# A change to a kernel

A Trainium2 kernel in raw Bass. Each change is traced through the code before it is run; then its result is given, and at the end why.

## The inputs

From the reference program:

~~~python
D_MODEL = 1024
BATCH = 1
SEQ = 256
DEPTH = 2
CHUNK = 64
N_A_LAYERS = DEPTH // 2
N_B_LAYERS = DEPTH - N_A_LAYERS
EPS = 1e-6
MA_HEADS = 8
MA_QK = 64
MA_V = D_MODEL // MA_HEADS
MA_CONV = 4
MA_QK_COLS = 2 * MA_HEADS * MA_QK
MA_PROJ = MA_QK_COLS + 2 * D_MODEL + 2 * MA_HEADS
SB_HEADS = 16
SB_DIM = D_MODEL // SB_HEADS
SB_BLOCK = 128
PEER_HEADS = 8
PEER_NKEYS = 128
PEER_EXPERTS = PEER_NKEYS * PEER_NKEYS
PEER_QDIM = 256
PEER_TOPK = 16
PEER_BLOCK = 128
PLE_DIM = 256
N_MIXERS = 2
D_FF = 2816
FFN_HALF = 0.5
MLA_HEADS = 16
MLA_Q_RANK = 512
MLA_KV_RANK = 256
MLA_NOPE = 64
MLA_ROPE = 32
MLA_V = 64
ROPE_THETA = 10000.0
FOX_HEADS = 16
FOX_HEAD_DIM = 64
Q_BLOCK = 128
N_MLA_LAYERS = (DEPTH + N_MIXERS - 1) // N_MIXERS
N_FOX_LAYERS = DEPTH // N_MIXERS
_drawn_inputs = setup_inputs
def setup_inputs(seed=0):
    out = dict(first_inputs(seed))
    for name, value in second_inputs(seed + 1).items():
        if name != "x":
            out[name + "_2"] = value
    return out
def setup_inputs(seed=0):
    import zlib
    import numpy as np
    out = dict(_drawn_inputs(seed))
    spreads = {}
    factors = {'ada_b': 3.315,
     'norm_mix_g': 6.409,
     'norm_ffn_g': 4.495,
     'ma_hnorm_g': 7.991,
     'kv_ada_b': 8.0,
     'kv_norm_g': 8.0,
     'k_norm_g': 8.0,
     'sb_q_norm_g': 8.0,
     'mla_g_q_lat_2': 3.612,
     'mla_g_qn_2': 3.76,
     'mla_g_kn_2': 3.477,
     'fox_g_qn_2': 3.949,
     'fox_g_kn_2': 3.056,
     'g_ple_2': 5.648}
    for name, (base, spread) in spreads.items():
        noise = np.random.default_rng([zlib.crc32(name.encode()), seed]).standard_normal(out[name].shape)
        drawn = base * np.exp(spread * noise) if base else spread * noise
        out[name] = __import__('jax').numpy.asarray(drawn.astype(out[name].dtype))
    for name, factor in factors.items():
        out[name] = (out[name] * factor).astype(out[name].dtype)
    return out
~~~

## The kernel

This version passes the check below. Parts that the changes do not touch are left out, as marked.

~~~python
import math
from contextlib import ExitStack
import numpy as np
import concourse.bass as bass
from concourse import mybir
F32 = mybir.dt.float32
F32R = mybir.dt.float32r
I32 = mybir.dt.int32
U32 = mybir.dt.uint32
ALU = mybir.AluOpType
ACT = mybir.ActivationFunctionType
AX = mybir.AxisListType
P = 128
S = 256
NT = S // P
D = 1024
KD = D // P
# ... lines 18 to 25 left out
FF = 2816
FB = FF // P
# ... lines 28 to 40 left out
def build(nc, d):
    ctx = ExitStack()
    with ctx:
        def sb(name, shape, dt=F32):
            return ctx.enter_context(nc.sbuf_tensor("sb_" + name, shape, dt))
        def sem(name):
            return ctx.enter_context(nc.semaphore(name))
        X = sb("x", [P, NT, D])
        H = sb("h", [P, NT, D])
# ... lines 50 to 55 stand in the diff
        W = sb("w", [P, RING, UNIT])
        WL = nc.alloc_sbuf_tensor_at("sb_w_lo", [P, RING, UNIT], F32R, offset=w_at)
        wh_at = nc.sbuf_base
        WH = sb("w_hi", [P, RING, UNIT], F32R)
        WHF = nc.alloc_sbuf_tensor_at("sb_w_hi_whole", [P, RING * UNIT], F32, offset=wh_at)
        GATE0 = WHF[:, 5 * UNIT:6 * UNIT]
        KVMOD = sb("kvmod", [P, 2 * D])
        warm = sb("warm", [P, TW], F32R)
        groups_sum = sb("groups_sum", [P, P])
        own_column = sb("own_column", [P, 32, 32])
        ident = sb("ident", [P, P])
        ones = sb("ones", [P, P])
        after = sb("after", [P, P])
        never = sb("never", [P, P])
        upto = sb("upto", [P, P])
        causal = sb("causal", [P, S])
        zrow = sb("zrow", [P, TW], F32R)
        iota16 = sb("iota16", [P, 16])
        eps = sb("eps", [P, 1])
        ccol = sb("ccol", [P, KD])
        ss = sb("ss", [P, 64])
        rms = sb("rms", [P, 64])
        rs = sb("rs", [P, 64])
        unread = sb("unread", [P, 1])
        small = sb("small", [P, 256])
        bias8 = sb("bias8", [16, 2])
        bias16 = sb("bias16", [16, 1])
        posi = sb("posi", [P, NT], I32)
        rs_row = sb("rs_row", [P, S])
        gain_cols = sb("gain_cols", [P, 108])
        eps_of = sb("eps_of", [P, 2])
        tok_sum = sb("tok_sum", [P, 6])
        tok_rms = sb("tok_rms", [P, 6])
        tok_rs = sb("tok_rs", [P, 6])
        rope_int = sb("rope_int", [P, NT * ROPE // 2], I32)
        r_freq_own = sb("rope_freq", [P, ROPE // 2])
        ARENA = 18432
        arena_at = nc.sbuf_base
        A = sb("arena", [P, ARENA])
        AR = nc.alloc_sbuf_tensor_at("sb_arena_r", [P, ARENA], F32R, offset=arena_at)
        PS = ctx.enter_context(nc.psum_tensor("ps", [P, 8, TW], F32))
        def part(start, *shape, of=None):
            n = int(np.prod(shape))
            assert start + n <= ARENA, (start, shape)
            v = (A if of is None else of)[:, start:start + n]
            if len(shape) == 2:
                v = v.rearrange("p (a b) -> p a b", b=shape[1])
            elif len(shape) == 3:
                v = v.rearrange("p (a b c) -> p a b c", b=shape[1], c=shape[2])
            elif len(shape) == 4:
                v = v.rearrange("p (a b c e) -> p a b c e", b=shape[1], c=shape[2], e=shape[3])
            return v
# ... lines 108 to 127 left out
        def linear(name, kc, tiles, width, out, fetch=None, root=None, soft=False, x=XT, of=None):
# ... lines 129 to 136 left out
        def prep(*parts_, soft=True, row=False, of_x=True):
            parts_ = [dict(src=src, chunks=chunks, gain=sum(n for _, n in column_gains[:k]), xt=xt, root=root)
# ... lines 139 to 141 left out
        def model_prep(gain, soft=True, row=False):
            prep((lambda t: X[:, t, :], KD, gain, 0, 0), soft=soft, row=row)
# ... lines 144 to 162 left out
        linear("ma_w_vo", KD, 4, TW, lambda t, j: ("copy by ACT", m_v[:, t, 4 * j:4 * j + 4, 0:MV]) if j < 2
# ... lines 164 to 168 left out
        turn([(lambda t, k: m_h[:, t, k * P:(k + 1) * P], KD, P, XT)])
        linear("ma_w_out", KD, 2, TW, residual(mod(2)), soft=True)
# ... lines 171 to 179 left out
        def embed(i):
# ... lines 181 to 183 left out
            linear(f"ple_gate{i}", KD, 2, TW, lambda t, j: ("sigmoid", e_g[:, t, j * TW:(j + 1) * TW]),
# ... lines 185 to 196 left out
        linear("mla_w_in", KD, 2, 400, copy_to(a_z, 400), root=0, soft=True)
# ... lines 198 to 204 left out
        linear("mla_w_o", KD, 2, TW, residual(None), soft=True)
# ... lines 206 to 218 left out
        linear("fox_w_o", KD, 2, TW, residual(None), soft=True)
# ... lines 220 to 230 left out
        unit_used = sem("unit_used")
        hi_ready = sem("hi_ready")
        lo_ready = sem("lo_ready")
        names = ["bank_ready", "bank_free0", "bank_free1", "rms_ready", "h_ready", "sq_ready", "sum_ready", "scaled_ready",
                 "turned", "turned_taken0", "turned_taken1",
                 "gates_in", "log_in", "log_out", "scan_ready", "rowsT_ready", "rows_taken", "floor_ready",
# ... lines 237 to 243 stand in the diff
                 "expert_free", "mix_free", "dots_ready", "gelu_ready", "weights_ready", "list_turned", "listed",
                 "weights_turned", "wide_ready",
                 "parts_ready", "whole_ready", "whole_taken", "claimed",
                 "mix_taken", "x_ready", "norm_root", "normed", "tile_turned", "tile_taken", "col_ready", "col_taken",
                 "head_squares", "head_sums", "head_roots", "heads_ready", "z_ready", "soft_ready", "lost_ready",
                 "between_ready", "exponent_in", "att_ready", "values_ready", "values_taken",
                 "key_scores", "score_ready", "queries_taken", "score_out0", "score_out1", "side_turned", "side_hi", "side_lo"]
        SEM = {n: sem(n) for n in names}
        row_loaded = [sem(f"row_loaded{q}") for q in range(ROWS)]
        def counts(st):
# ... lines 254 to 256 left out
            if n:
                c = dict(parts_ready=n, whole_ready=n, whole_taken=n)
            c.update(own_counts(st))
            return c
        def own_counts(st):
# ... lines 262 to 265 left out
            elif k == "linear":
                c = dict(bank_ready=st["tiles"])
                if st["out"](0, 0)[0] == "residual":
                    c.update(x_added=2 * st["tiles"])
# ... lines 270 to 273 left out
            elif k == "prep":
                n = sum(p["chunks"] for p in st["parts"])
                c = dict(chunk_turned=n, chunk_hi=n, chunk_lo=n, root_ready=len(st["parts"]), rs_ready=len(st["parts"]))
                if st["row"]:
                    c.update(diag_ready=1, rs_spread=1, row_ready=1)
            elif k == "linearT":
                n = (4 if isinstance(st["dst"], tuple) else 2) * st["tiles"]
                c = dict(bank_ready=3 * st["tiles"], turned_taken0=n, turned_taken1=n)
            elif k == "gates":
                c = dict(gates_in=1, log_in=1, log_out=1, scan_ready=1, rowsT_ready=1, rows_taken=1, floor_ready=1)
            elif k == "norm":
                g = NT * -(-st["width"] // (4 * P))
                c = dict(rms_ready=NT, h_ready=NT, turned=g, turned_taken0=g, turned_taken1=g)
            elif k == "turn":
                g = sum(NT * -(-j[1] // 4) for j in st["jobs"])
                n = g if isinstance(st["jobs"][0][3], tuple) else g // 2
                c = dict(turned=g, turned_taken0=n, turned_taken1=n)
            elif k == "headnorm":
                c = dict(sq_ready=NT, sum_ready=NT, rms_ready=1)
            elif k == "mla_in":
                c = dict(bank_ready=7, bank_free0=7, bank_free1=7, turned=16, turned_taken0=8, turned_taken1=8,
                         sq_ready=8, sum_ready=3, rms_ready=2, key_roots=1, keys_ready=1, roped=1)
            elif k == "fox_in":
                c = dict(bank_ready=6, bank_free0=6, bank_free1=6, turned=16, turned_taken0=8, turned_taken1=8,
                         sq_ready=4, sum_ready=4, rms_ready=2, key_roots=1, keys_ready=1, gates_in=1, log_in=1, log_out=1)
            elif k == "conv":
                c = dict(conv_ready=8)
            elif k == "mlstm":
                c = dict(decay_spread=MH, exponent_ready=MH, exp_ready=MH, scores_ready=MH, probs_ready=MH,
                         pv_ready=MH, pv_taken=MH)
            elif k == "subkeys":
                c = dict(bank_ready=7, score_out0=1, score_out1=1)
            elif k == "topk":
                c = dict(top_shifted=1, top_exp=1, picked=1)
            elif k == "weave":
                c = dict(top_shifted=5, top_exp=5, picked=5)
            elif k == "attend":
                n = AH // HG
# ... lines 312 to 318 stand in the diff
        units_before = 0
        norms_before = 0
        split_before = 0
        for st in STAGES:
            base.append(dict(running))
            for n_, v_ in counts(st).items():
                running[n_] += v_
            st["unit0"] = units_before
            st["units"] = {"linear": st.get("tiles", 0) * st.get("kc", 0) // 2,
                           "linearT": st.get("tiles", 0) * KD // 2, "gates": st.get("groups", 0), "subkeys": 1,
                           "ffn": 3 * FB, "mla_in": 14, "fox_in": 25}.get(st["kind"], 0)
            st["floats"] = {"linear": 2 * st.get("width", 0), "subkeys": 2 * PK}.get(st["kind"], UNIT)
            st["ada0"] = units_before + st["units"]
            units_before += st["units"] + len(st.get("ada", ())) * KD // 2 + len(st.get("loads", ()))
            st["split0"] = split_before
            split_before += st["units"]
        for st, after_ in zip(STAGES, STAGES[1:] + [{}]):
# ... lines 336 to 338 left out
        for n, st in enumerate(STAGES):
            st["row_of"] = STAGES[n - 1] if n and STAGES[n - 1].get("row") else None
# ... lines 341 to 364 left out
        for st in STAGES[1:]:
            groups.append(groups[-1] + (not st.get("soft")))
        def at(st, name, n=0):
            return base[st["n"]][name] + n
# ... lines 369 to 399 left out
        def picking(t, score, cand, hot, rest, h0=0, heads=PH):
# ... lines 401 to 410 left out
            return dict(t=t, h0=h0, heads=heads, score=score, cand=cand, hot=hot,
# ... lines 412 to 451 left out
        WOVEN_GAINS = (("norm_mix_g1", KD), ("kv_norm_g", KD))
# ... lines 453 to 474 left out
        def soft_small(g):
            return [small[:, 24 * g + n:24 * g + n + 2 * HG] for n in (0, 8, 16)]
        def copied_by(i):
            return 1 if i in (7, 8, 10, 11) else 0
        def copies_of(i):
            return sum(copied_by(n) == copied_by(i) for n in range(i + 1))
        def score_banks(g):
# ... lines 482 to 489 stand in the diff
        r_ang = small[:, 64:128]
        r_turn = small[:, 128:192]
        r_cs = small[:, 192:256]
        r_int = rope_int[:, :]
        r_gain = small[:, 0:2 * ROPE]
        r_table = [x[:, 0:NT * 2 * ROPE].rearrange("p (c t n) -> p c t n", c=2, t=NT) for x in (groups_sum, after)]
        q_squares = [x[:, 0:AH * MLA_D] for x in (KVMOD, MOD[:, 4 * D:6 * D])]
# ... lines 497 to 505 left out
        def used(pos, turn=0):
            return RING + pos + 1 + turn * RING
        def split_hi(act, st, q, turn=0):
# ... lines 509 to 516 left out
        def upper_part(act, st, q, turn=0):
            pos = st["unit0"] + q
            act.wait_ge(w_loaded[pos % RING], (turn + pos // RING + 1) * 16)
            nc.scalar.activation(columns_of(st, q, WH[:, pos % RING, :]), columns_of(st, q, W[:, pos % RING, :]), ACT.Copy
                                 ).then_inc(hi_ready, 1)
        def split_lo(dve, st, q, turn=0):
# ... lines 523 to 525 left out
        def lower_part(eng, e, st, q, turn=0):
            pos = st["unit0"] + q
# ... lines 528 to 532 left out
        def _(sp):
            sp.dma_start(X[:, :, :], d["x"]).then_inc(inputs_loaded, 16)
            def load(st, n, pos, turn):
                sp.wait_ge(unit_used, turn * RING + pos + 1)
# ... lines 537 to 539 left out
            for st in STAGES:
                units, pos = st["units"], st["unit0"]
# ... lines 542 to 546 left out
                for q in range(turns * RING, units):
                    if st.get("sources"):
                        name, n = st["sources"][q]
                        sp.wait_ge(unit_used, pos + q + 1)
# ... lines 551 to 554 left out
                for n, (name, idx, floats) in enumerate(st.get("loads", ())):
                    sp.wait_ge(unit_used, pos + n + 1)
                    sp.dma_start(W[:, (pos + n) % RING, 0:floats], d[name][idx]
                                 ).then_inc(w_loaded[(pos + n) % RING], 16)
                for n, c in enumerate(st.get("ada", ())):
                    for u in range(KD // 2):
                        pos = st["ada0"] + 4 * n + u
                        sp.wait_ge(unit_used, pos + 1)
# ... lines 563 to 569 left out
        def _(pool):
# ... lines 571 to 622 left out
            def keys_scaled(st, k, source):
                pool.wait_ge(SEM["key_roots"], at(st, "key_roots", 1))
                for t in range(NT):
                    root = rs[:, t * AH:(t + 1) * AH].unsqueeze(2)
                    for lo, hi, x in source(t):
                        ins = pool.tensor_tensor(k(t)[:, :, lo:hi], x, root.to_broadcast([P, AH, hi - lo]), ALU.mult)
                ins.then_inc(SEM["keys_ready"], 1)
            def mla_in(st):
                keys_scaled(st, lambda t: a_k[:, t, :, :], lambda t: (
                    (0, NOPE, a_kn[:, t, :].rearrange("p (h e) -> p h e", e=NOPE)),
                    (NOPE, MLA_D, r_pe[:, t, :].unsqueeze(1).to_broadcast([P, AH, ROPE]))))
# ... lines 634 to 660 left out
        def _(pe):
            mm, tr = nc.tensor.matmul, nc.tensor.transpose
            pe.wait_ge(consts_ready, 1)
            pe.drain().then_inc(unit_used, RING)
            PASSES = ((0, 0), (0, 1), (1, 0))
# ... lines 666 to 672 left out
            def moving(st, q, turn, lhs, kc, width, halves, free):
                per = kc // 2
                for u in range(per):
# ... lines 676 to 679 left out
                    for t in range(halves):
# ... lines 681 to 686 left out
                        if t == halves - 1:
                            ins.then_inc(unit_used, 1)
# ... lines 689 to 694 left out
            def spread_roots(st, bank):
                if st["row_of"]:
                    pe.wait_ge(SEM["diag_ready"], at(st["row_of"], "diag_ready", 1))
# ... lines 698 to 700 left out
            def prep(st):
# ... lines 702 to 707 left out
                for p in st["parts"]:
                    for c in range(p["chunks"]):
                        if st["woven"]:
                            pe.wait_ge(SEM["x_ready"], 3 * NT + c // (KD // 2))
                        elif st["soft"] and st["of_x"]:
                            pe.wait_ge(SEM["x_added"], at(st, "x_added") - (2 if c < KD // 2 else 0))
# ... lines 714 to 742 left out
            def products(st, n):
                pairs = spare_banks(st)
                bank = pairs[n % len(pairs)][0]
                if n >= len(pairs):
                    pe.wait_ge(SEM["parts_ready"], at(st, "parts_ready", n - len(pairs) + 1))
                for u in range(KD // 2):
# ... lines 749 to 756 left out
                    ins.then_inc(unit_used, 1)
# ... lines 758 to 780 left out
            def linearT(st):
                input_turned(st)
                for j in range(st["tiles"]):
                    for u in range(KD // 2):
                        w = [x.rearrange("p (k n) -> p k n", n=TW) for x in unit_of(st, j * KD // 2 + u)]
                        for b in range(4):
# ... lines 787 to 797 left out
                            if b == 3:
                                ins.then_inc(unit_used, 1)
                            elif u == KD // 2 - 1:
                                ins.then_inc(SEM["bank_ready"], 1)
            def gates(st):
                for g in range(st["groups"]):
# ... lines 804 to 808 left out
                    ins.then_inc(unit_used, 1)
# ... lines 810 to 829 left out
            def block_of(st, u0, kc, xt, pair, free=None, chunks=None):
                for u in range(kc // 2):
# ... lines 832 to 834 left out
                    for t in range(NT):
# ... lines 836 to 841 left out
                        if t == 1:
                            ins.then_inc(unit_used, 1)
                        elif u == kc // 2 - 1:
                            ins.then_inc(SEM["bank_ready"], 1)
            def half_heads(st, u0, part_, pair, chunks=None):
                for i in range(2):
# ... lines 848 to 851 left out
                    for t in range(NT):
# ... lines 853 to 857 left out
                        if t == 1:
                            ins.then_inc(unit_used, 1)
# ... lines 860 to 888 left out
            def fox_in(st):
# ... lines 890 to 893 left out
                pe.wait_ge(SEM["row_ready"], at(st["row_of"], "row_ready", 1))
# ... lines 895 to 898 left out
                ins.then_inc(unit_used, 1)
# ... lines 900 to 956 left out
            def subkeys(st):
                input_turned(st)
                w = [x[:, 0:2 * PK].rearrange("p (k n) -> p k n", n=PK) for x in unit_of(st, 0)]
                for t in range(NT):
                    for b in range(16):
# ... lines 962 to 964 left out
                        if b % 4 == 3:
                            ins.then_inc(unit_used if t * 4 + b // 4 == 7 else SEM["bank_ready"], 1)
            def weave(st):
# ... lines 968 to 997 left out
                def chain(t):
# ... lines 999 to 1009 left out
                    def column(x=w_xT):
# ... lines 1011 to 1014 left out
                        for u in range(4):
# ... lines 1016 to 1019 left out
                            ins.then_inc(unit_used, 1)
                            units += 1
                        cols += 1
                    def scores(g):
# ... lines 1024 to 1026 left out
                        for odd in range(2):
                            mm(PS[:, 3 + odd, 0:(t + 1) * 2 * P].rearrange("p (a b s) -> p a b s", a=2, s=P)[:, :, t, :],
                               upto[:, :], never[:, :].unsqueeze(1).to_broadcast([P, 2, P]), start=True, stop=False,
                               skip_group_check=True)
                        for b in range(t, -1, -1):
                            for pair in range(HG // 2):
                                for odd in range(2):
                                    rows, at_ = slice(odd * SD, odd * SD + SD), (pair * (t + 1) + b) * P
                                    ins = mm(PS[:, 3 + odd, at_:at_ + P],
                                             w_kT[rows, g * HG // 2 + pair, b * P:(b + 1) * P],
                                             w_qT[rows, g * HG // 2 + pair, :], start=b < t, stop=True,
                                             skip_group_check=True)
                        pe.drain().then_inc(SEM["z_ready"], 1)
                    def between(g):
# ... lines 1041 to 1043 left out
                        ins = mm(out(t), after[:, :], block(t), start=True, stop=True)
                        if t:
                            mm(out(0), after[:, :], block(0), start=True, stop=False)
                            ins = mm(out(0), ones[:, :], block(1), start=False, stop=True)
                        ins.then_inc(SEM["between_ready"], 1)
                    def values(g):
# ... lines 1050 to 1052 left out
                        for h in range(HG):
                            hh = g * HG + h
                            for b in range(t + 1):
                                ins = mm(PS[:, 7, h * SD:(h + 1) * SD], by_block(w_att[g % 2], t)[:, b, h % 2 * 2 + h // 2, :],
# ... lines 1057 to 1113 left out
                    for b in range(16):
                        ins = mm(PS[:, 3 + b // 4, b % 4 * P:(b % 4 + 1) * P], w_queryT[:, b, :],
                                 W[:, units % RING, b % 2 * PK:(b % 2 + 1) * PK], start=True, stop=True)
                        if b % 4 == 3:
                            ins.then_inc(unit_used if b == 15 else SEM["key_scores"], 1)
# ... lines 1119 to 1122 left out
            def scores(st, g):
# ... lines 1124 to 1126 left out
                for h in range(HG):
                    hh = g * HG + h
                    for t, (bank, at_, n) in enumerate(((0, h * P, P), (1 + h // 2, (h % 2) * S, S))):
                        ins = mm(PS[:, b0 + bank, at_:at_ + n], st["qT"][0:dk, hh, t * P:(t + 1) * P],
                                 st["kT"][0:dk, hh, 0:n], start=True, stop=True)
                ins.then_inc(SEM["scores_ready"], 1)
            def attend(st):
# ... lines 1134 to 1145 left out
                def values(g):
# ... lines 1147 to 1153 left out
                    for h in range(HG):
                        hh = g * HG + h
                        o = lambda t: PS[:, g % 2, t * 256 + h * AV:t * 256 + (h + 1) * AV]
                        mm(o(0), probT[:, h * P:(h + 1) * P], v(0, hh), start=True, stop=True)
                        late = 4 * P + h * S
                        mm(o(1), probT[:, late:late + P], v(0, hh), start=True, stop=False)
                        ins = mm(o(1), probT[:, late + P:late + S], v(1, hh), start=False, stop=True)
# ... lines 1161 to 1183 left out
                heads_out(1)
                keep_warm(8)
                probs_turned(3)
                values(3)
                heads_out(2)
                heads_out(3)
            def ffn(st):
# ... lines 1191 to 1202 stand in the diff
                    w = unit_of(st, q, turn)
                    for t in range(NT):
                        for n, (x, c) in enumerate(PASSES):
                            for half in range(2):
                                ins = mm(PS[:, 4 + 2 * t + half, :], f_hidden[x][:, f % 2, t * P:(t + 1) * P],
                                         w[c][:, half * TW:(half + 1) * TW], start=False, stop=f == FB - 1 and n == 2,
                                         skip_group_check=True)
                    ins.then_inc(unit_used, 1)
                gate_up(0, 0, 0, 0)
# ... lines 1212 to 1217 stand in the diff
                        down(4 + 3 * b, b, i, i * 2)
                gate_up(3 * FB - 4, FB - 1, 0, 0)
                down(3 * FB - 2, FB - 2, 0, 0)
                down(3 * FB - 1, FB - 1, 0, 0)
            parts = dict(prep=prep, ada=ada, topk=topk, conv=modulations, norm=norm, headnorm=headnorm, linear=linear,
                         linearT=linearT, gates=gates, mlstm=mlstm, turn=turn, subkeys=subkeys, weave=weave,
                         mla_in=mla_in, fox_in=fox_in, attend=attend, ffn=ffn)
# ... lines 1225 to 1230 left out
        def _(act):
# ... lines 1232 to 1246 left out
            for n, name in enumerate(("mla_g_qn", "mla_g_kn")):
# ... lines 1248 to 1261 left out
            def prep(st):
# ... lines 1263 to 1266 left out
                for p in st["parts"]:
                    for c in range(p["chunks"]):
                        act.wait_ge(SEM["chunk_turned"], at(st, "chunk_turned", n + 1))
                        f(XT[0][:, p["xt"] + c, :], PS[:, st["bank0"] + n % 4, n // 4 * S:(n // 4 + 1) * S], ACT.Copy,
# ... lines 1271 to 1281 left out
            def roots_spread(st, bank):
                if st["row_of"]:
                    act.wait_ge(SEM["rs_spread"], at(st["row_of"], "rs_spread", 1))
                    f(rs_row[:, :], PS[:, bank, 0:S], ACT.Copy).then_inc(SEM["row_ready"], 1)
            def linear(st):
# ... lines 1287 to 1291 left out
                for j in range(st["tiles"]):
# ... lines 1293 to 1300 left out
                    for t in range(NT):
                        what, dst, *_ = st["out"](t, j)
                        if what in ("sigmoid", "copy by ACT") or (what == "copy" and t == 0):
                            if t == 0:
                                act.wait_ge(SEM["bank_ready"], at(st, "bank_ready", j + 1))
                            else:
                                act.wait_ge(unit_used, used(st["unit0"] + (j + 1) * per - 1))
# ... lines 1308 to 1310 left out
                            func = ACT.Sigmoid if what == "sigmoid" else ACT.Copy
# ... lines 1312 to 1316 left out
                    if j == 0 and st["fetch"]:
                        act.wait_ge(SEM["side_turned"], at(st, "side_turned", 1))
                        f(st["fetch"][2][0], PS[:, 0, :].rearrange("p (a b) -> p a b", b=S), ACT.Copy
                          ).then_inc(SEM["side_hi"], 1)
            def linearT(st):
# ... lines 1322 to 1324 left out
                for j in range(st["tiles"]):
                    for q in range(4 * j + 4, min(4 * j + 8, st["units"])):
                        split_hi(act, st, q)
                    for b in range(0, 4, 1 if parts_ else 2):
                        n = 4 * j + b
                        if b == 3:
                            act.wait_ge(unit_used, used(st["unit0"] + 4 * j + 3))
                        else:
                            act.wait_ge(SEM["bank_ready"], at(st, "bank_ready", 3 * j + b + 1))
                        f((st["dst"][0] if parts_ else st["dst"])[:, n, :], PS[:, n % 8, 0:S], ACT.Copy
# ... lines 1335 to 1341 left out
            def gates(st):
# ... lines 1343 to 1345 left out
                act.wait_ge(unit_used, used(st["unit0"] + st["groups"] - 1))
# ... lines 1347 to 1354 left out
            def taken(st, jobs):
                n = 0
                for _, chunks, width, dst in jobs:
                    for t in range(NT):
                        for c0 in range(0, chunks, 4):
                            if n % 2 == 0 or isinstance(dst, tuple):
                                c1 = min(c0 + 4, chunks)
                                act.wait_ge(SEM["turned"], at(st, "turned", n + 1))
                                f((dst[0] if isinstance(dst, tuple) else dst)[0:width, c0:c1, t * P:(t + 1) * P],
                                  PS[0:width, n % 8, 0:(c1 - c0) * P].rearrange("p (a b) -> p a b", b=P),
                                  ACT.Copy).then_inc(SEM["turned_taken0"], 1)
# ... lines 1366 to 1414 left out
            def subkeys(st):
# ... lines 1416 to 1420 left out
                act.wait_ge(unit_used, used(st["unit0"]))
            def part_of(st, n):
                act.wait_ge(unit_used, used(st["ada0"] + 4 * n + 3))
# ... lines 1424 to 1426 left out
                f(PARTIAL[0:SUMS, n % 2, :], PS[0:SUMS, pairs[n % len(pairs)][0], :], ACT.Copy).then_inc(SEM["parts_ready"], 1)
# ... lines 1428 to 1451 left out
            def weave(st):
# ... lines 1453 to 1455 left out
                def gather(w, k):
                    layer, t, kind = window(w)
                    if w == 0 and k == 0:
# ... lines 1459 to 1472 left out
                        for row, name in enumerate(("fox_g_qn", "fox_g_kn", "mla_g_qn", "mla_g_kn")):
                            act.dma_start(w_head_gains[row:row + 1, :], d[name][0:64].unsqueeze(0)).then_inc(gains_loaded, 16)
# ... lines 1475 to 1500 left out
                def chain(t):
# ... lines 1502 to 1508 left out
                    def taken(dst, jobs=2, gain=1.0):
                        nonlocal turns
                        for b in range(jobs):
                            act.wait_ge(SEM["tile_turned"], turns + 1)
                            f(dst[:, 4 * b:4 * b + 4, :], PS[:, 3 + turns % 2, :].rearrange("p (a b) -> p a b", b=P),
                              ACT.Copy, scale=gain).then_inc(SEM["tile_taken"], 1)
# ... lines 1515 to 1521 left out
                    def column(dst):
                        nonlocal cols, units
                        units += 4
                        act.wait_ge(unit_used, used(units - 1))
                        if dst is not None:
                            f(dst, PS[:, 5 + cols % 3, :], ACT.Copy).then_inc(SEM["col_taken"], 1)
# ... lines 1528 to 1571 left out
                    for g in range(4):
# ... lines 1573 to 1579 left out
                        f(H[:, t, g * 256:(g + 1) * 256], PS[:, 7, 0:256], ACT.Copy).then_inc(SEM["values_taken"], 1)
# ... lines 1581 to 1600 left out
                    for b in range(4):
                        if b == 3:
                            act.wait_ge(unit_used, used(units))
                        else:
                            act.wait_ge(SEM["key_scores"], 3 * t + b + 1)
                        f(w_score[:, 4 * b:4 * b + 4, :], PS[:, 3 + b, :].rearrange("p (a b) -> p a b", b=PK), ACT.Copy
# ... lines 1607 to 1613 left out
            def block_taken(st, n, t, dst, root):
# ... lines 1615 to 1619 left out
                f(dst, src, ACT.Copy, scale=tok_rs[:, 2 * root + t:2 * root + t + 1]).then_inc(SEM[f"bank_free{t}"], 1)
            def heads_taken(st, first, dst, width, gain):
                for n in range(first, first + 8, 2):
                    act.wait_ge(SEM["turned"], at(st, "turned", n + 1))
                    t, h0 = n % 8 // 4, n % 4 * 4
                    f(dst[0:width, h0:h0 + 4, t * P:(t + 1) * P],
                      PS[0:width, n % 4, :].rearrange("p (a b) -> p a b", b=P), ACT.Copy,
# ... lines 1627 to 1724 left out
            def attend(st):
                def copied(g):
                    for n in range(3):
                        i = 3 * g + n
                        if copied_by(i) == 0:
                            act.wait_ge(SEM["probsT_ready"], at(st, "probsT_ready", i + 1))
                            f(st["probT"][g % 2][:, n * TW:(n + 1) * TW], PS[:, 3 + i % 2, :], ACT.Copy
                              ).then_inc(SEM["probsT_taken0"], 1)
                def heads_out(g):
                    act.wait_ge(SEM["chunk_turned"], at(st, "chunk_turned", g + 1))
                    f(XT[0][:, 2 * g:2 * g + 2, :], PS[:, 2, :].rearrange("p (a b) -> p a b", b=S), ACT.Copy
# ... lines 1736 to 1747 left out
                exps(st, 3)
                heads_out(1)
                copied(3)
                heads_out(2)
                heads_out(3)
            def ffn(st):
                def hidden(fb, i):
# ... lines 1755 to 1760 stand in the diff
                    f(f_hidden[0][:, b, :], f_raw[:, b, :], ACT.Copy).then_inc(SEM["hidden_hi"], 1)
                ffn_schedule(act, lambda q, i: split_hi(act, st, q, i), hidden)
                ahead(st)
            parts = dict(prep=prep, ada=modulations, norm=norm, linear=linear, linearT=linearT, gates=gates, conv=conv, mlstm=mlstm,
                         headnorm=headnorm, turn=turn, subkeys=subkeys, topk=topk,
                         weave=weave, mla_in=mla_in, fox_in=fox_in, attend=attend, ffn=ffn)
            for st in STAGES:
# ... lines 1768 to 1776 left out
        def _(dve):
# ... lines 1778 to 1780 left out
            def rope_angles():
# ... lines 1782 to 1797 left out
                stt(ang[:, 1], turns[:, 1], -big, ang[:, 1], ALU.mult, ALU.add)
                dve.drain()
                stt(ang[:, 1], turns[:, 1], -(2 * math.pi - big), ang[:, 1], ALU.mult, ALU.add)
                dve.drain()
                ts(ang[:, 0], ang[:, 1], math.pi / 2, None, ALU.add)
                dve.drain()
                for above, sign in ((ALU.is_gt, -1.0), (ALU.is_lt, 1.0)):
                    ts(r_turn, r_ang, -sign * math.pi, sign * 2 * math.pi, above, ALU.mult)
                    dve.drain()
                    tt(r_ang, r_ang, r_turn, ALU.add)
# ... lines 1808 to 1814 left out
            def prep(st):
                n = 0
                for p in st["parts"]:
                    for c in range(p["chunks"]):
                        dve.wait_ge(SEM["chunk_hi"], at(st, "chunk_hi", n + 1))
                        stt(XT[1][:, p["xt"] + c, :], PS[:, st["bank0"] + n % 4, n // 4 * S:(n // 4 + 1) * S],
                            gain_cols[:, p["gain"] + c:p["gain"] + c + 1], XT[0][:, p["xt"] + c, :].bitcast(F32),
# ... lines 1822 to 1825 left out
                for m, p in enumerate(st["parts"]):
# ... lines 1827 to 1837 left out
            def linear(st):
# ... lines 1839 to 1842 left out
                for j in range(st["tiles"]):
# ... lines 1844 to 1847 left out
                    for t in range(NT):
                        what, dst, *gate = st["out"](t, j)
                        if what == "residual" or (what == "copy" and t == 1):
                            if t == 0:
                                dve.wait_ge(SEM["bank_ready"], at(st, "bank_ready", j + 1))
                            else:
                                dve.wait_ge(unit_used, used(st["unit0"] + (j + 1) * per - 1))
# ... lines 1855 to 1863 left out
                            elif gate[0] is None:
                                tt(dst, dst, src, ALU.add).then_inc(SEM["x_added"], 1)
                            else:
# ... lines 1867 to 1870 left out
                                tt(dst, dst, tmp, ALU.add).then_inc(SEM["x_added"], 1)
# ... lines 1872 to 1876 left out
            def linearT(st):
# ... lines 1878 to 1881 left out
                for j in range(st["tiles"]):
                    for q in range(4 * j + 4, min(4 * j + 8, st["units"])):
                        split_lo(dve, st, q)
                    for b in range(4) if parts_ else (1, 3):
# ... lines 1886 to 1891 left out
                        if b == 3:
                            dve.wait_ge(unit_used, used(st["unit0"] + 4 * j + 3))
# ... lines 1894 to 1896 left out
            def log_sigmoid_cumsum(st, m, pre, e, t_, out):
# ... lines 1898 to 1901 left out
                v.tensor_tensor_scan(out=out[0:m, :], data0=t_[0:m, :], data1=zrow[0:m, 0:S].bitcast(F32), initial=0.0,
                                     op0=ALU.add, op1=ALU.add)
# ... lines 1904 to 2100 left out
            def topk(st):
                dve.wait_ge(SEM["score_out0"], at(st, "score_out0"))
                best_halves(PICK_FIRST)
                dve.wait_ge(unit_used, used(STAGES[st["n"] - 1]["unit0"]))
                best_pairs(PICK_FIRST)
                chosen(st, PICK_FIRST, 0)
            def weave(st):
# ... lines 2108 to 2141 left out
                def last_mix_in():
                    dve.wait_ge(SEM["mix_free"], 4 * PSLOTS)
                    for c in range(2):
# ... lines 2145 to 2147 left out
                        tt(X[:, 1, cols], X[:, 1, cols], H[:, 1, cols], ALU.add).then_inc(SEM["x_ready"], 1)
                def mix_in(t, layer):
# ... lines 2150 to 2153 left out
                    tt(X[:, t, :], X[:, t, :], H[:, t, :], ALU.add).then_inc(SEM["x_ready"], 1)
                def chain(t):
# ... lines 2156 to 2161 left out
                    def norm(shift, scale):
# ... lines 2163 to 2170 left out
                        tt(h, h, shift, ALU.add).then_inc(SEM["normed"], 1)
# ... lines 2172 to 2220 left out
                    for j in range(2):
                        dve.wait_ge(unit_used, used(st["unit0"] + len(st["loads"]) // NT * t + 24 + 4 * j + 3))
# ... lines 2223 to 2243 left out
            def block_taken(st, n, dst, root, unit):
                dve.wait_ge(unit_used, used(st["unit0"] + unit))
# ... lines 2246 to 2273 left out
            def roped_key(st):
# ... lines 2275 to 2282 left out
                tt(r_pe[:, :, half:ROPE], r_pe_tmp[:, 1, :, 0:half], r_pe_tmp[:, 0, :, half:ROPE], ALU.add)
            def query_heads(st, n):
# ... lines 2285 to 2288 left out
                for t in range(NT):
                    x = a_q[:, t, h0 * MLA_D:h1 * MLA_D].rearrange("p (h e) -> p h e", e=MLA_D)[:, :, NOPE:MLA_D]
                    for c in range(2):
                        tt(r_tmp[:, t, c, 0:h1 - h0, :], x,
                           r_table[0][:, c, t, :].unsqueeze(1).to_broadcast([P, h1 - h0, ROPE]), ALU.mult)
                dve.drain()
                for t in range(NT):
# ... lines 2296 to 2298 left out
                    tt(x[:, :, NOPE + half:MLA_D], y[:, 1, :, 0:half], y[:, 0, :, half:ROPE], ALU.add)
# ... lines 2300 to 2336 left out
            def fox_in(st):
# ... lines 2338 to 2350 left out
                dve.wait_ge(SEM["row_ready"], at(st["row_of"], "row_ready", 1))
                dve.wait_ge(unit_used, used(st["unit0"] + 12))
                tt(fx, PS[0:AH, 0, 0:S], rs_row[0:AH, :], ALU.mult).then_inc(SEM["gates_scaled"], 1)
# ... lines 2354 to 2370 left out
            def shifted(st, g):
# ... lines 2372 to 2376 left out
                tt(early, PS[:, b0, :].rearrange("p (h n) -> p h n", n=P),
                   causal[:, P:S].unsqueeze(1).to_broadcast([P, HG, P]), ALU.add)
                tt(late, PS[:, b0 + 1:b0 + 3, :].rearrange("p a (h n) -> p (a h) n", n=S),
                   causal[:, :].unsqueeze(1).to_broadcast([P, HG, S]), ALU.add)
# ... lines 2381 to 2387 left out
            def attend(st):
                def out(g):
# ... lines 2390 to 2394 left out
                    for t in range(NT):
                        tt(H[:, t, g * 256:(g + 1) * 256].rearrange("p (h n) -> p h n", n=AV),
                           PS[:, g % 2, t * 256:(t + 1) * 256].rearrange("p (h n) -> p h n", n=AV),
                           rsum[:, t * HG:(t + 1) * HG].unsqueeze(2).to_broadcast([P, HG, AV]), ALU.mult)
# ... lines 2399 to 2406 left out
                def heads_out(g):
                    dve.wait_ge(SEM["chunk_hi"], at(st, "chunk_hi", g + 1))
                    hi, lo = (x[:, 2 * g:2 * g + 2, :] for x in XT)
# ... lines 2410 to 2420 left out
                copied(3)
                out(3)
                heads_out(2)
                heads_out(3)
            def ffn(st):
                def hidden(fb, i):
# ... lines 2427 to 2435 stand in the diff
                    dve.wait_ge(SEM["hidden_hi"], at(st, "hidden_hi", fb + 1) + 2 * i)
                    tt(f_hidden[1][:, b, :], f_raw[:, b, :], f_hidden[0][:, b, :].bitcast(F32), ALU.subtract
                       ).then_inc(SEM["hidden_ready"], 1)
                ffn_schedule(dve, lambda q, i: split_lo(dve, st, q, i), hidden)
                ahead(st)
                dve.wait_ge(unit_used, used(st["unit0"] + 3 * FB - 1))
                for c in range(2):
                    for t in range(NT):
                        x = X[:, t, c * TW:(c + 1) * TW]
                        stt(x, PS[:, 4 + 2 * t + c, :], 0.5, x, ALU.mult, ALU.add).then_inc(SEM["x_added"], 1)
            parts = dict(prep=prep, norm=norm, linear=linear, linearT=linearT, gates=gates, conv=conv, mlstm=mlstm,
# ... lines 2447 to 2453 left out
def kernel(**inputs):
# ... lines 2455 to 2461 left out
    def blocks(w):
        return w.reshape(KD, P, -1, P).transpose(2, 1, 0, 3).reshape(-1, P, UNIT)
    def padded(w):
        return blocks(np.pad(w, ((0, 0), (0, P - w.shape[1]))))
    def swiglu(w_in, w_out):
        g, u, down = blocks(w_in[:, :FF]), blocks(w_in[:, FF:]), w_out.reshape(FB, P, D)
        order = [g[0], u[0]]
        for f in range(1, FB):
            order += [g[f], u[f], down[f - 1]]
        return np.stack(order + [down[FB - 1]])
# ... lines 2472 to 2538 left out
~~~

## The check

Each version is built for the chip and then run in the instruction-level simulator with its race detector on. The run must end, and the outputs must be finite and agree with the reference within bounds. A version can fail by a data race, a semaphore race, a deadlock, NaN or inf, wrong values, a read of memory that it has not written, or a refusal by the build. The simulator fills memory that was never written with NaN and refuses most reads of bytes that still belong to an earlier tile.

## Change 1, to the kernel above

~~~diff
--- before.py
+++ after.py
@@ -50,6 +50,8 @@
         xt_at = nc.sbuf_base
         XT = (sb("xT_hi", [P, KD, S], F32R), sb("xT_lo", [P, KD, S], F32R))
         XTF = nc.alloc_sbuf_tensor_at("sb_xT_whole", [P, 2 * KD * S], F32, offset=xt_at)
+        XTB = nc.alloc_sbuf_tensor_at("sb_xT_both", [P, 2 * KD * S], F32R, offset=xt_at
+                                      )[:, :].rearrange("p (x k s) -> p k x s", x=2, k=KD)
         MOD = sb("mod", [P, 6 * D])
         GAIN = sb("gain", [P, 2, D])
         w_at = nc.sbuf_base
@@ -237,7 +239,7 @@
                  "decay_spread", "exponent_ready", "exp_ready", "scores_ready", "scores_taken", "probs_ready", "pv_ready",
                  "pv_taken", "max_ready", "probsT_ready",
                  "probsT_taken0", "probsT_taken1", "conv_ready",
-                 "hidden_gate", "hidden_silu", "hidden_raw",
+                 "hidden_low", "hidden_gate", "hidden_silu", "hidden_raw",
                  "x_added", "chunk_turned", "chunk_hi", "chunk_lo", "root_ready", "rs_ready", "diag_ready", "rs_spread",
                  "row_ready", "gains_turned", "gates_scaled", "hidden_hi", "hidden_ready",
                  "cond_ready", "angles_ready", "sines_ready", "key_roots", "keys_ready", "roped", "decay_ready", "h_in_psum", "top_shifted", "top_exp", "picked",
@@ -312,7 +314,7 @@
                 c = dict(scores_ready=n, scores_taken=n, max_ready=n, exp_ready=2 * n, probsT_ready=3 * n, probsT_taken0=8,
                          probsT_taken1=4, pv_ready=n, pv_taken=n, chunk_turned=n, chunk_hi=n, chunk_lo=n)
             elif k == "ffn":
-                c = dict(x_added=2 * NT, hidden_gate=FB, hidden_silu=FB, hidden_raw=FB, hidden_hi=FB, hidden_ready=FB)
+                c = dict(x_added=2 * NT, hidden_low=FB, hidden_gate=FB, hidden_silu=FB, hidden_raw=FB, hidden_hi=FB, hidden_ready=FB)
             return c
         base = []
         running = {n: 0 for n in names}
@@ -482,8 +484,9 @@
             return (0, 5)[g % 2]
         def heads_of(src, t, n):
             return src[:, t, 0:n]
-        f_gate = part(0, 2, S)
-        f_raw = part(2 * S, 2, S)
+        f_both = part(0, 2, 2, S)
+        f_gate, f_raw = f_both[:, :, 0, :], f_both[:, :, 1, :]
+        f_low = part(8 * S, 2, 2, S)
         f_hidden = (part(4 * S, 2, S, of=AR), part(6 * S, 2, S, of=AR))
         r_freq = r_freq_own[:, :]
         r_pos = rms[:, 62:62 + NT]
@@ -1191,12 +1194,14 @@
                 def gate_up(q, f, turn, lap):
                     for a in range(2):
                         w = [x.rearrange("p (k n) -> p k n", n=P) for x in unit_of(st, q + a, turn)]
+                        bank = 2 * (f % 2) + a
                         for k in range(KD):
                             if a == 0 and isinstance(q, int) and q == 0:
                                 chunks_ready(st, k + 1)
-                            for n, (x, c) in enumerate(PASSES):
-                                ins = mm(PS[:, f % 2, a * S:(a + 1) * S], w[c][:, k, :], XT[x][:, k, :],
-                                         start=k + n == 0, stop=k == KD - 1 and n == 2)
+                            mm(PS[:, bank, :].rearrange("p (x s) -> p x s", x=2), w[0][:, k, :], XTB[:, k, :, :],
+                               start=k == 0, stop=k == KD - 1, skip_group_check=True)
+                            ins = mm(PS[:, bank, 0:S], w[1][:, k, :], XT[0][:, k, :], start=False, stop=k == KD - 1,
+                                     skip_group_check=True)
                         ins.then_inc(unit_used, 1)
                 def down(q, f, turn, lap):
                     pe.wait_ge(SEM["hidden_ready"], at(st, "hidden_ready", f + 1) + lap)
@@ -1212,6 +1217,7 @@
                 spread_roots(st, 2)
                 for b in range(4):
                     mm(PS[:, 4 + b, :], zrow[:, 0:P], zrow[:, :], start=True, stop=False, skip_group_check=True)
+                pe.wait_ge(SEM["row_ready"], at(st["row_of"], "row_ready", 1))
                 with pe.Fori(0, (FB - 2) // 2) as i:
                     for b in range(2):
                         gate_up(2 + 3 * b, b + 1, i, i * 2)
@@ -1755,6 +1761,8 @@
                     b = fb % 2
                     if isinstance(i, int) and fb == 0:
                         roots_spread(st, 2)
+                    act.wait_ge(unit_used, used(st["unit0"] + (1 if fb == 0 else 3 * fb), i))
+                    f(f_low[:, b], PS[:, 2 * b:2 * b + 2, S:2 * S], ACT.Copy).then_inc(SEM["hidden_low"], 1)
                     act.wait_ge(SEM["hidden_gate"], at(st, "hidden_gate", fb + 1) + 2 * i)
                     f(f_gate[:, b, :], f_gate[:, b, :], ACT.Silu).then_inc(SEM["hidden_silu"], 1)
                     act.wait_ge(SEM["hidden_raw"], at(st, "hidden_raw", fb + 1) + 2 * i)
@@ -2427,9 +2435,11 @@
                     b = fb % 2
                     if isinstance(i, int) and fb == 0:
                         dve.wait_ge(SEM["row_ready"], at(st["row_of"], "row_ready", 1))
-                    dve.wait_ge(unit_used, used(st["unit0"] + (1 if fb == 0 else 3 * fb), i))
-                    tt(f_gate[:, b, :], PS[:, b, 0:S], rs_row[:, :], ALU.mult).then_inc(SEM["hidden_gate"], 1)
-                    tt(f_raw[:, b, :], PS[:, b, S:2 * S], rs_row[:, :], ALU.mult)
+                    dve.wait_ge(SEM["hidden_low"], at(st, "hidden_low", fb + 1) + 2 * i)
+                    tt(f_both[:, b], PS[:, 2 * b:2 * b + 2, 0:S], f_low[:, b], ALU.add)
+                    dve.drain()
+                    tt(f_both[:, b], f_both[:, b], rs_row[:, :].unsqueeze(1).to_broadcast([P, 2, S]), ALU.mult
+                       ).then_inc(SEM["hidden_gate"], 1)
                     dve.drain()
                     dve.wait_ge(SEM["hidden_silu"], at(st, "hidden_silu", fb + 1) + 2 * i)
                     tt(f_raw[:, b, :], f_raw[:, b, :], f_gate[:, b, :], ALU.mult).then_inc(SEM["hidden_raw"], 1)
~~~

### Trace

1. The diff, hunk by hunk.
   - `XTB`: a third F32R name at `xt_at`, viewed `p k x s`.
   - `names` gains `hidden_low`, and `counts` for ffn gains `hidden_low=FB`.
   - `f_both = part(0, 2, 2, S)` carries `f_gate` and `f_raw` as interleaved views; `f_low = part(8 * S, 2, 2, S)` is new.
   - PE `gate_up`: bank becomes `2 * (f % 2) + a`, so banks 0 to 3. It issues one 512-column matmul with `XTB` and one 256-column matmul with `w[1]`.
   - PE waits on `row_ready` before the `Fori`.
   - ACT `hidden`: a `unit_used` wait, a copy of the upper halves of two banks to `f_low`, and an increment of `hidden_low`.
   - DVE `hidden`: a wait on `hidden_low`, an add, a drain, a multiply by `rs_row`, and an increment of `hidden_gate`.

2. Does `XTB` name the right bytes? `XT[0]` and `XT[1]` are each 8*256 = 2048 words per partition, allocated back to back, and `XTF` already spans 4096 words from `xt_at`. Element (k, x, s) sits at x*2048 + k*256 + s, which is `XT[x][:, k, s]`. The bytes are written as F32R through `XT`, the same dtype. For f = 0 the `chunks_ready(st, k + 1)` call stands before the first read of chunk k. The previous code also read both halves of chunk k directly after that call, so the need for hi and lo is the same. The new name ends at the same byte as `XTF`, and `w_at` is not shifted by its extent.

3. Is the matmul legal and the sum right? The moving operand is [128, 2, 256], 512 columns. The output is one whole 2 KiB bank, the limit the Trainium skill gives in its PSUM page. At k = 0, `start=True` clears the bank's bits and overwrites all 512 columns. The `w[1]` matmul with `start=False` then adds to columns 0:256. For k = 1 to 7 both add. Columns 0:S hold w_hi*x_hi + w_lo*x_hi and S:2S hold w_hi*x_lo. Their sum is the three products of `PASSES`. No second group opens in the bank, since gate and up now have separate banks. The early `stop` on the wide matmul at k = 7 changes nothing on the chip, because the skill's PSUM page gives `last_mm` no observable effect. Both matmuls carry `skip_group_check=True`.

4. Bank reuse by PE. f = 0 uses banks 0 and 1, f = 1 uses 2 and 3, f = 2 uses 0 and 1, and f = 21 uses 2 and 3.
   - Trip i = 0: `gate_up(2, 1)` writes 2 and 3; `down(4, 0)` waits for `hidden_ready` 1; `gate_up(5, 2)` writes 0 and 1. `hidden_ready` 1 comes from DVE after its reads of banks 0 and 1, and those followed ACT's `hidden_low`. Both readers are finished.
   - Middle trip i = 5: f = 11 writes banks 2 and 3. `down` for f = 9 in trip 4 waited for `hidden_ready` 10.
   - Last trip i = 9: f = 19 and 20, downs 18 and 19. Then `gate_up(62, 21)` writes 2 and 3 after the wait for `hidden_ready` 20, which is f = 19.
   
   The accumulators stay in banks 4 to 7, so they do not meet the new banks.

5. Does `spread_roots(st, 2)` collide with f = 1 in bank 2? PE writes bank 2, ACT copies `PS[:, bank, 0:S]` to `rs_row` and increments `row_ready`. The added `pe.wait_ge(SEM["row_ready"], ...)` stands before the first `gate_up` that touches bank 2, which closes it.

6. Bank 1 is now written earlier, at f = 0, a = 1. Could a reader of the previous stage still be in it? At a = 0 all eight chunks are waited for, k = 0 to 7. Even a prep that used bank 1 would be finished with it. An older linear's residual reads precede DVE's prep work in program order, and ACT's earlier reads precede its chunk copies. No open reader is visible.

7. Can the new PE wait hang? It needs ACT to reach `roots_spread` in `hidden(0, 0)`. That waits for `rs_spread`, issued by PE before the new wait. The danger is ACT splitting a unit before `hidden(0)` that needs unit 2 freed, for example ring position 8. The body of `ffn_schedule` is left out, so its prologue cannot be read. `RING` is 6, since one trip uses 6 units while `used` advances `turn * RING`. Units up to 7 need only units 0 and 1, which PE has used before the wait. Only a schedule running more than a full ring ahead of `hidden(0)` would hang, and no printed line shows one.

8. Does ACT's copy see finished data? `used(st["unit0"] + (1 if fb == 0 else 3 * fb), i)`: fb = 0 gives unit 1, fb = 1 unit 3, fb = 2 unit 6, fb = 21 unit 63. The gate/up pairs are units 0,1; 2,3; 5,6; 62,63, so these match. The increment sits on the final `w[1]` matmul. The skill's TensorE page states that matmuls complete in program order, so the wide matmul into S:2S is finished too. The same order covers DVE through `hidden_low`.

9. Values of `hidden_low`: one increment per fb, 22 in all. Loop waits are fb + 1 + 2*i: fb = 1, i = 0 gives 2; fb = 2, i = 9 gives 21; the final fb = 21 gives 22. One engine increments it, in order, and `FB` in `counts` carries the base forward.

10. Cross waits of ACT and DVE. ACT: `unit_used`, `hidden_low`, then `hidden_gate`, then Silu. DVE: `hidden_low`, then `hidden_gate`, then `hidden_silu`. Each waits for something the other produced earlier in the same call. Formerly ACT already depended on that `unit_used` value through `hidden_gate`, and DVE already depended on ACT entering the same `hidden`. No cycle is added between these two.

11. Bank conflicts between ACT and DVE: ACT reads S:2S of banks 2b and 2b+1, DVE reads 0:S of the same banks. Disjoint columns would still collide, but DVE waits for the copy's own completion increment. PE is meanwhile in the other pair or in 4 to 7.

12. SBUF hazards. `f_both` takes words 0 to 1023, `f_hidden` 1024 to 2047, `f_low` 2048 to 3071, within 18432. ACT rewrites `f_low[:, b]` at fb + 2; at fb it waited for `hidden_gate`, incremented after the DVE add and a drain. DVE rewrites `f_both[:, b]` at fb + 2 after `hidden_hi` for fb, so ACT's reading of `f_raw` is over. The drain between the add and the in-place multiply covers DVE's read after write, which the skill's VectorE page says is otherwise unsafe. The drain after the multiply covers the later read of `f_raw`. Silu touches only the gate half.

13. Could words 2048 to 3071 hold live data across an ffn? The other arena views are left out. Stages before it have handed their results through X and the prep, and nothing printed keeps arena data alive through ffn or loads it early.

14. Operands: `part` with three shapes yields [P, 2, 2, S], and `f_both[:, b]` is [P, 2, S], matching `PS[:, 2*b:2*b+2, S:2*S]`. The DVE add has one PSUM input and one SBUF input, so the limit of one PSUM tensor holds. Outputs are fp32 in SBUF. The Advanced Engine page allows one instruction to read several PSUM banks. The broadcast of `rs_row` is an ordinary [P, 2, S] view, and DVE still waits on `row_ready` at fb = 0.

15. Weighing. No fault is met in the printed lines. The riskiest new access is `gate_up` writing bank 2 at f = 1 against ACT's copy of the spread roots; the added `row_ready` wait closes it. What remains is the unseen prologue of `ffn_schedule` and the unseen arena map. The forecast is that the version passes.

Verdict before the run: it passes the check (chance of passing: 84 in 100).

### Result

The version read memory that it had not written, or went out of bounds.

~~~text
RuntimeError: Attempt to read data for sbuf tensor sb_xT_both_50 (id: 11) accessed memory that's potentially conflicting with
  - sb_xT_hi (line 45, 
~~~

## Trying a fix

The message, cut after `sb_xT_hi (line 45,`, refuses a read through `sb_xT_both` because its bytes conflict with `sb_xT_hi`. Line 45 is likely the allocation inside `sb`. The change allocates `XTB` at `xt_at` as a separate tensor, and no printed line writes through it. `prep` writes chunks through `XT[0]` and `XT[1]`, the tensors `sb_xT_hi` and `sb_xT_lo`; the new wide matmul in `gate_up` then reads `XTB[:, k, :, :]`. The offsets x*2048 + k*256 + s are right, but the bytes still belong to the tensors that wrote them, whatever the semaphores order. A repair has to give the writers and the wide reader one tensor. Making `XT` two views of one allocation does so at one place, keeps the wide matmul, and leaves every writer's line alone.

~~~diff
--- before.py
+++ after.py
@@ -49,8 +49,9 @@
         H = sb("h", [P, NT, D])
         xt_at = nc.sbuf_base
-        XT = (sb("xT_hi", [P, KD, S], F32R), sb("xT_lo", [P, KD, S], F32R))
+        XTA = sb("xT", [P, 2 * KD * S], F32R)
+        XT = (XTA[:, 0:KD * S].rearrange("p (k s) -> p k s", s=S),
+              XTA[:, KD * S:2 * KD * S].rearrange("p (k s) -> p k s", s=S))
         XTF = nc.alloc_sbuf_tensor_at("sb_xT_whole", [P, 2 * KD * S], F32, offset=xt_at)
-        XTB = nc.alloc_sbuf_tensor_at("sb_xT_both", [P, 2 * KD * S], F32R, offset=xt_at
-                                      )[:, :].rearrange("p (x k s) -> p k x s", x=2, k=KD)
+        XTB = XTA[:, :].rearrange("p (x k s) -> p k x s", x=2, k=KD)
         MOD = sb("mod", [P, 6 * D])
         GAIN = sb("gain", [P, 2, D])
~~~

Writes through `XT` and the read through `XTB` now name the same tensor, so the refused read has no foreign owner. The space stays 2*8*256 = 4096 words at `xt_at`, and `XTF` keeps its place. The printed uses of `XT` only slice it, which views allow; a left-out line might need a tensor handle. The new `row_ready` wait, the banks and `f_low` have not yet been run through and could hide a second fault. Passing is likely. Chance of passing: 82 in 100.

The patched version passed the check.

The pass confirms that one tensor for the writers and the wide read satisfies the simulator. The bytes, instructions and waits stay as they were, so the patch quiets the ownership check and mends no order or value. It gives up none of change 1. The `row_ready` wait, the new banks and `f_low` passed along with it, none tested alone, and the patched version was not run on a chip.

## Why change 1 failed

The rule comes from the check's statement on bytes of an earlier tile: the simulator wants bytes read through the tensor that wrote them. The exact bookkeeping is inferred. Before the change, `PASSES` read each half through `XT[x]`, the name its writers used.

On a chip the old operand would have fetched the intended words: the Trainium skill's SBUF page takes an operand as a start address with steps and counts. The checker alone objects.

The trace in hindsight. Step 2 went wrong. It asked "Does `XTB` name the right bytes?" and closed on the address sum, the dtype and the precedent that "`XTF` already spans 4096 words". It noted that the bytes are "written as F32R through `XT`" and assumed that a write under one name serves a read under another. `XTF` shows only that an alias may be allocated, since no printed line reads through it what `XT` wrote.

The printed code hinted at the rule. Where an F32 view of F32R data is needed, it keeps the tensor: `XT[0][:, p["xt"] + c, :].bitcast(F32)` and `f_hidden[0][:, b, :].bitcast(F32)`, though `XTF` and `A` offer F32 names over those bytes.

Step 15 then ranked bank 2 as the riskiest access, when the new name was. The bank and semaphore counts in steps 4, 8 and 9 hold, and the patched version passes with them unchanged.

To carry over. When a change adds an `alloc_sbuf_tensor_at` name over existing tensors and reads through it, find the write made through that same name; equal addresses and dtype do not satisfy this simulator. Views of one allocation, as in the patched version, keep writer and reader under one tensor.
